# A change to a kernel

A Trainium2 kernel in raw Bass. Each change is traced through the code before it is run; then its result is given, and at the end why.

## The inputs

From the reference program:

~~~python
D_MODEL = 1024
BATCH = 1
SEQ = 512
DEPTH = 1
MEM_LEN = 256
RMS_EPS = 1e-6
RW_HEADS = 8
RW_HEAD_DIM = 64
RW_WIDTH = RW_HEADS * RW_HEAD_DIM
DECAY_LORA = 64
AAA_LORA = 64
LNX_EPS = 64e-5
L2_EPS = 1e-12
SW_HEADS = 8
SW_KV_HEADS = 2
SW_GROUP = SW_HEADS // SW_KV_HEADS
SW_HEAD_DIM = 64
SW_WIDTH = SW_HEADS * SW_HEAD_DIM
SW_KV_WIDTH = SW_KV_HEADS * SW_HEAD_DIM
WINDOW = 128
BLOCK = 128
ROPE_THETA = 10000.0
NEG_INF = -1e30
X_HEADS = 4
X_HEAD_DIM = 128
X_WIDTH = X_HEADS * X_HEAD_DIM
N_BRANCHES = 3
IN_SPLITS = (RW_WIDTH, RW_WIDTH, RW_WIDTH, DECAY_LORA, AAA_LORA, RW_WIDTH,
             SW_WIDTH, SW_KV_WIDTH, SW_KV_WIDTH, SW_WIDTH,
             X_WIDTH, X_WIDTH,
             N_BRANCHES * D_MODEL)
IN_WIDTH = sum(IN_SPLITS)
N_MEM = 256
A_HEADS = 8
HEAD_DIM = 64
A_WIDTH = A_HEADS * HEAD_DIM
IDX_HEADS = 4
IDX_DIM = 64
TOPK_MAX = 256
Q_BLOCK = 128
B_GROUPS = 8
B_WIDTH = D_MODEL - A_WIDTH
CONV_B_WIDTH = 31
MIX_WIDTH = A_WIDTH + B_WIDTH
D_FF = 2816
def setup_inputs(seed=0):
    out = dict(first_inputs(seed))
    for name, value in second_inputs(seed + 1).items():
        if name != "x":
            out[name + "_2"] = value
    return out
def setup_inputs(seed=0):
    import zlib
    import numpy as np
    out = dict(_drawn_inputs(seed))
    spreads = {}
    factors = {'mem_norm_g': 8.0,
     'w2': 3.443,
     'a0': 2.819,
     'k_k': 3.345,
     'lnx_g': 2.698,
     'lnx_b': 8.0,
     'q_norm_g': 8.0,
     'k_norm_g': 8.0,
     'sinks': 8.0,
     'xq_norm_g': 8.0,
     'xk_norm_g': 8.0,
     'norm_mix_g_2': 3.431,
     'conv_b_b_2': 3.574,
     'ln_b_g_2': 5.698,
     'ln_b_b_2': 7.142,
     'norm_cross_g_2': 8.0,
     'norm_mem_g_2': 8.0,
     'norm_ffn_g_2': 3.988,
     'ffn_conv_b_2': 6.032,
     'norm_final_g_2': 2.952}
    for name, (base, spread) in spreads.items():
        noise = np.random.default_rng([zlib.crc32(name.encode()), seed]).standard_normal(out[name].shape)
        drawn = base * np.exp(spread * noise) if base else spread * noise
        out[name] = __import__('jax').numpy.asarray(drawn.astype(out[name].dtype))
    for name, factor in factors.items():
        out[name] = (out[name] * factor).astype(out[name].dtype)
    return out
~~~

## The kernel

This version passes the check below. Parts that the changes do not touch are left out, as marked.

~~~python
import math
from contextlib import ExitStack
import numpy as np
import concourse.bass as bass
from concourse import mybir
P = 128
T = 512
NT = T // P
D = 1024
KD = D // P
M = 256
HD = 64
C = 64
# ... lines 14 to 36 left out
CST = {}
# ... lines 38 to 40 left out
    CST[_name] = (sum(n for _, n in CST.values()), _n)
NCST = sum(n for _, n in CST.values())
# ... lines 43 to 73 left out
    after = np.where(col > row, MASKED, 0.0)
# ... lines 75 to 78 left out
class Signal:
    def __init__(self, sem):
        self.sem, self.n = sem, 0
    def inc(self, ins):
        ins.then_inc(self.sem, 1)
        self.n += 1
def build(nc, xt, memt, mem2t, weights, cols_d, cst_d, wa2_d, pos_d, pos2_d, out_d):
# ... lines 86 to 90 left out
    ADD, SUB, MUL, MAX, MIN = ALU.add, ALU.subtract, ALU.mult, ALU.max, ALU.min
    with ExitStack() as ctx:
# ... lines 93 to 99 left out
        cst = sb("cst", [P, NCST])
# ... lines 101 to 104 left out
        tmp = sb("tmp", [P, 4, T])
# ... lines 106 to 109 left out
        def take(*shape):
            n = int(np.prod(shape))
            a = arena[:, top[0]:top[0] + n]
            top[0] += n
            assert top[0] <= ARENA, (top, shape)
            names = "abc"[:len(shape)]
            if len(shape) == 1:
                return a
            return a.rearrange(f"p ({' '.join(names)}) -> p {' '.join(names)}",
                               **{m: s for m, s in zip(names[1:], shape[1:])})
        ya, yb, yc = take(4, T), take(4, T), take(4, T)
        r, k, v = take(4, T), take(4, T), take(4, T)
        kk, bb = take(4, T), take(4, T)
# ... lines 123 to 138 left out
        gexp = sb("gexp", [P, 4, 8])
        end_attn = top[0]
# ... lines 141 to 153 stand in the diff
        partial = [sq[:, 0], sq[:, 1], sq[:, 2], sq[:, 3], trig[:, 0], trig[:, 1], late[:, 0], late[:, 1]]
        gn_sq = arena[:, arena2:arena2 + 4 * T].rearrange("p (a b) -> p a b", a=4)
        rwy = memq
# ... lines 157 to 196 left out
        def set_sums(name, n):
            if name == "front sets":
                at = (v, r)[n % 2]
            elif name == "gates":
                at = gate_sums
            elif name == "gates a":
                at = (bb, kk)[n % 2]
            else:
                at = wsum8[:, n % 2]
# ... lines 206 to 215 left out
        def con(name, i=0, n=P):
            o, m = CST[name]
            return cst[:, o + i * n:o + (i + 1) * n]
        def tok(t, n=P):
            return slice(t * n, (t + 1) * n)
# ... lines 221 to 226 left out
        v_done, v_read = signal("vbank_done"), signal("vbank_read")
        a_done, a_read = signal("abank_done"), signal("abank_read")
        o_done, o_read = signal("obank_done"), signal("obank_read")
# ... lines 230 to 236 left out
        th_ready, silu_done = signal("th_ready"), signal("silu_done")
        rope_done = signal("rope_done")
        bias_ready, exp_done, p_ready, pt_ready = (signal(n) for n in ("bias_ready", "exp_done", "p_ready", "pt_ready"))
        tm_ready, gram_ready, ml_ready, ml_free, wu_ready, state_ready, y_ready = (signal(n) for n in (
            "tm_ready", "gram_ready", "ml_ready", "ml_free", "wu_ready", "state_ready", "y_ready"))
        xx_ready, xt_ready = signal("xx_ready"), signal("xt_ready")
        mn_ready, av_ready = signal("mn_ready"), signal("av_ready")
# ... lines 244 to 278 left out
        GATE_SETS = len(GATES)
        GATE_PAIRS = 7 + 2 + 2
# ... lines 281 to 304 left out
        FILL1 = stage_groups("attention fill", "gates")
        CROSSKV = [(who, n or KD) for who, n in stage_groups("cross kv", "conv norm")]
        GATED = [("dve", 4), ("dve", 4), ("dve", 4), ("act", 2), ("dve", 4), ("dve", 4)] * GATE_SETS
# ... lines 308 to 336 left out
        CHUNKS = []
# ... lines 338 to 357 left out
        for g, (_, n) in enumerate(groups):
# ... lines 359 to 366 left out
        for m, (_, a, b, at) in enumerate(CHUNKS):
# ... lines 368 to 396 left out
        def window_jobs():
            jobs = []
            for b in range(NT):
                k0 = max(b - 1, 0) * P
                nk = (b + 1) * P - k0
                for kv in range(2):
                    for u_ in range(2):
# ... lines 404 to 410 left out
                        jobs.append((nk, HD ** -0.5, score, mask, cols[:, head:head + 3:2], pv,
                                     lambda o, rows=rows: o[rows, 0:2 * P].rearrange("p (i t) -> p i t", i=2),
                                     yb[rows, pairs, tok(b)], yb[rows, pairs, tok(b)]))
            return jobs
        def memory_jobs():
            jobs = []
            for hd in range(4):
                for j in range(2):
# ... lines 419 to 421 left out
                    dst = yc[:, hd, tok(j, 2 * P)]
                    jobs.append((M, P ** -0.5, score, None, None, pv, lambda o: o[:, 0:2 * P], dst, dst))
            return jobs
        def sparse_jobs():
            jobs = []
            for b in range(NT):
# ... lines 428 to 430 left out
                for p0 in range(0, 4, n):
                    for u_ in range(2):
                        rows, pairs = slice(64 * u_, 64 * u_ + 64), slice(p0, p0 + n)
# ... lines 434 to 436 left out
                        jobs.append((nk, HD ** -0.5, score, mask, None, pv,
                                     lambda o, rows=rows, n=n: o[rows, 0:n * P].rearrange("p (i t) -> p i t", i=n),
# ... lines 439 to 462 left out
        LAST_HALVES = [(KD - 2, slice(0, HT)), (KD - 1, slice(HT, T)), (KD - 2, slice(HT, T)), (KD - 1, slice(0, HT))]
        SCALED_BY_POOL = (6, 7)
        MEM_ORDER = (4, 5, 6, 7, 0, 1, 2, 3)
        v_of_jobs = []
        P_BEFORE = 8 + 16
        O_BEFORE = P_BEFORE + (2 + 5 + 2) * 2 * NT
        KK_AT = 8
        KK_TILES = {9: (0, 1, 2), 10: (3,)}
        TANH_AT = (11, 17, 20, 23)
        KEYS_AT = (13, 18, 21, 24)
        APPLY_AT = (15, 19, 22, 25)
        MIXED = [(lwa, 12)] + [(k[:, i, :], 4 + i) for i in range(4)] + [
            (dst[:, i, :], m + i) for i in range(4) for dst, m in ((r, 0), (v, 8))]
# ... lines 476 to 485 left out
        def _(pe):
            mm = nc.tensor.matmul
# ... lines 488 to 536 left out
                    def product(o, lhs, rhs):
                        for k in range(4):
                            last = mm(o, lhs(k), rhs(k), start=k == 0, stop=k == 3)
                        return last
# ... lines 541 to 577 left out
                def product(o, lhs, rhs):
                    for k in range(4):
                        last = mm(o, lhs(k), rhs(k), start=k == 0, stop=k == 3)
                    return last
# ... lines 582 to 634 left out
                def product(o, lhs, rhs, ends=False):
                    for k in range(4):
                        last = mm(o, lhs(k), rhs(k), start=k == 0, stop=k == 3)
                        if ends and k == 3:
                            end_group(last)
                        if k % 2:
                            yield
# ... lines 642 to 676 left out
            def fill(work, pairs=1):
                for _ in range(pairs):
                    next(work, None)
# ... lines 680 to 714 left out
            def take_bank(kind):
                b0, done, read = rings[kind]
                n = state[kind]
                state[kind] += 1
                if n >= 2:
                    pe.wait_ge(read.sem, n - 1)
                return bank[b0 + n % 2]
            def take_pair(kind):
                _, _, read = rings[kind]
                n = state[kind]
                state[kind] += 2
                if n:
                    pe.wait_ge(read.sem, n)
                return {"v": vpair, "a": apair, "o": opair}[kind]
# ... lines 729 to 860 left out
            inject[KK_AT].append(lambda: norm_sums(con("head_ones"), 4, 1))
            pe.wait_ge(wa2_in.sem, 16)
            attention(memory_jobs() + window_jobs(), work, inject=inject, first=8)
            finish(work)
# ... lines 865 to 1012 stand in the diff
                    pe.wait_ge(o_read.sem, state["o"])
                for c in range(2):
# ... lines 1015 to 1022 left out
                    for hd in range(8):
                        i, p0 = hd // 2, 64 * (hd % 2)
# ... lines 1025 to 1027 left out
                    if cc < 7:
                        o = take_bank("v")
                        for hd in range(8):
                            i, p0 = hd // 2, 64 * (hd % 2)
                            last = mm(o[p0:p0 + 64, i * HD:(i + 1) * HD], MT[p0:p0 + 64, c, i * HD:(i + 1) * HD],
# ... lines 1033 to 1039 stand in the diff
                single("v", con("head_ones"), rwy[:, i, :])
                fill(last_fill)
            fill(last_fill)
            pe.wait_ge(v_read.sem, state["v"])
# ... lines 1044 to 1061 left out
            pe.wait_ge(v_read.sem, state["v"])
            pe.wait_ge(o_read.sem, state["o"])
# ... lines 1064 to 1076 left out
            for t in range(SEL):
                nk = (2 + t) * P
                for hd in range(4):
                    p0 = 64 * (hd % 2)
# ... lines 1081 to 1111 left out
            pe.wait_ge(o_read.sem, state["o"])
            pe.wait_ge(v_read.sem, state["v"])
# ... lines 1114 to 1148 left out
            fast_stage("cross o", oc, lambda: pe.wait_ge(o_read.sem, state["o"] - 2), lambda: pe.wait_ge(o_read.sem, state["o"]))
# ... lines 1150 to 1163 left out
                def product(o, lhs, rhs):
                    for c in range(4):
                        last = mm(o, lhs(c), rhs(c), start=c == 0, stop=c == 3)
                    return last
# ... lines 1168 to 1188 left out
                def product(o, lhs, rhs, opens=False, closes=False):
                    for c in range(nk):
                        k = k0 + c
                        last = mm(o, lhs(c), rhs(k), start=opens and k == 0, stop=closes and k == HF - 1)
                    return last
# ... lines 1194 to 1223 left out
        def _(act):
# ... lines 1225 to 1235 left out
            def do(ins, sig=act_chain):
                sig.inc(ins)
                act.wait_ge(sig.sem, sig.n)
            def do_at(ins, sig, count):
                ins.then_inc(sig.sem, 1)
# ... lines 1241 to 1246 left out
            def a_in():
                st["a"] += 1
                act.wait_ge(a_done.sem, st["a"])
                return bank[4 + (st["a"] - 1) % 2]
# ... lines 1251 to 1276 left out
            def silu_in(dst):
                o = dense_in()
                n = st["th"]
                if n >= 2:
                    act.wait_ge(silu_done.sem, n - 1)
# ... lines 1282 to 1301 left out
            def read_through(reading, stage_, pairs):
                while reading["done"] < through(stage_, pairs):
                    if stage_[reading["done"]][0] == "act":
                        reading["todo"].pop(0)()
                    reading["done"] += 1
            def attention(jobs, stage_=(), todo=(), fills=even_fills, before={}, first=99, outputs=False):
# ... lines 1308 to 1311 left out
                for i in range(n + 3 if outputs else n + 2):
# ... lines 1313 to 1315 left out
                    if outputs and 1 <= i <= n:
# ... lines 1317 to 1321 left out
                        for u_ in range(U):
                            pb = bufs["att"][0][:, s, u_ * nk:(u_ + 1) * nk]
                            ins = fn(pb, pb, ACT.Copy, scale=small[:, s, 8 + u_:9 + u_])
# ... lines 1325 to 1328 left out
                    if i < n:
# ... lines 1330 to 1335 left out
                        if mask is None:
                            act.wait_ge(v_done.sem, v_of[i] + 1)
# ... lines 1338 to 1344 left out
                    if 2 <= i <= n + 1:
# ... lines 1346 to 1348 left out
                        if outputs and i >= 4:
                            act.wait_ge(o_done.sem, o_base + i - 3 + paired_with(i - 4, first))
                        elif st["pt"] > 2:
                            act.wait_ge(o_done.sem, st["pt"] - 2 + (i >= 4 and paired_with(i - 4, first)))
# ... lines 1353 to 1356 left out
                    for j in taken_in(i + 1, n, first) if outputs else ():
                        view, dst = jobs[j][6:8]
                        st["o"] += 1
                        act.wait_ge(o_done.sem, st["o"] + paired_with(j, first))
                        do_at(fn(dst, view(bank[6 + (st["o"] - 1) % 2]), ACT.Copy), o_read, st["o"])
                read_through(reading, stage_, 4 * len(stage_))
            def a_read_inc(n=1):
                act.sem_inc(a_read.sem, n)
                a_read.n += n
            def a_pair():
                st["a"] += 2
                act.wait_ge(a_done.sem, st["a"])
                return apair
            def token_rows(dst):
# ... lines 1371 to 1379 stand in the diff
            nc.scalar.preload_act_table_set("natural_log_exp_and_others")
            act.wait_ge(cols_in.sem, 16)
# ... lines 1382 to 1385 left out
            act.dma_start(cst[:, P:NCST], cst_d[:, P:NCST]).then_inc(cst_in.sem, 16)
# ... lines 1387 to 1411 left out
            def silu_of(n):
                if n >= 2:
                    act.wait_ge(silu_done.sem, n - 1)
# ... lines 1415 to 1465 left out
            act.wait_ge(head_done.sem, 4)
            act.wait_ge(silu_done.sem, 12)
# ... lines 1468 to 1502 stand in the diff
            norms([rwy[:, i, :] for i in range(4)], 1, 1.0 / HD, col("eps_lnx"))
            bufs["lo"] = sq
# ... lines 1505 to 1645 left out
        def _(dve):
# ... lines 1647 to 1656 left out
            def do(ins, sig=dve_chain):
                sig.inc(ins)
                dve.wait_ge(sig.sem, sig.n)
            def signal_now(sig):
                dve.sem_inc(sig.sem, 1)
                sig.n += 1
            def tt(out, a, b, op, sig=dve_chain):
                do(V.tensor_tensor(out, a, b, op), sig)
# ... lines 1665 to 1670 left out
            def copy(out, a, sig=dve_chain):
                do(V.tensor_copy(out, a), sig)
            def v_in(later=0):
                st["v"] += 1
                dve.wait_ge(v_done.sem, st["v"] + later)
                return bank[2 + (st["v"] - 1) % 2]
# ... lines 1677 to 1681 left out
            def read_through(reading, stage_, pairs):
                while reading["done"] < through(stage_, pairs):
                    f = reading["todo"].pop(0)
                    if f is not None:
                        f()
                    reading["done"] += 1
# ... lines 1688 to 1710 left out
            def angles(src, name, sig, which, raw_=tmp[:, 0], out=trig, parts=(0, 1)):
                if 0 in parts:
                    dve.wait_ge(src.sem, 16)
# ... lines 1714 to 1778 left out
            def attention(jobs, stage_=(), todo=(), fills=even_fills, after={}, first=99, outputs=True, later={}):
# ... lines 1780 to 1804 left out
                for i in range(n + 4):
# ... lines 1806 to 1826 left out
                    for j in taken_in(i, n, first):
# ... lines 1828 to 1833 left out
                        dve.wait_ge(o_done.sem, st["o"] + paired_with(j, first))
# ... lines 1835 to 1888 left out
            def fast_weights(name, n, parts=range(4)):
                g = start[name] + n * (6 if name == "gates" else 1)
                if n >= 2 and name != "gates":
                    dve.wait_ge(dense_done.sem, g - 1)
                a, b = (panel(group_panel(g) + i) for i in range(2))
                a11, a12, a21, a22 = a[:, 0:4], a[:, 4:8], b[:, 0:4], b[:, 4:8]
                out = [o.rearrange("p (a b) -> p a b", a=4) for o in set_sums(name, n)]
                for i in parts:
                    l, r_, op = ((a21, a22, ADD), (out[0], a11, SUB), (a11, a21, SUB), (a12, out[1], SUB))[i]
                    tt(out[i], l, r_, op, wsum_ready)
# ... lines 1899 to 1966 left out
                do(V.tensor_tensor_scan(E[1], con("restart", 0, T), E[0], 0.0, MUL, ADD))
# ... lines 1968 to 1999 left out
            after[12] = lambda: dve.wait_ge(silu_done.sem, 8)
            shifted(0)
            dve.wait_ge(silu_done.sem, 4)
# ... lines 2003 to 2033 left out
                    tt(partial[j], partial[j], tmp[:, 2], ADD)
# ... lines 2035 to 2047 stand in the diff
                return vpair
            def o_pair():
                st["o"] += 2
                dve.wait_ge(o_done.sem, st["o"])
                return opair
            def o_single():
# ... lines 2054 to 2126 stand in the diff
                    if cc:
                        o = v_in()
                        ys = rwy[:, :, tok(cc, C)]
                        tt(ys, ys, o[:, 0:4 * C].rearrange("p (i t) -> p i t", i=4), ADD, v_read)
                        if cc < 7:
                            o = v_in()
                            tt(tmp[:, 2, 0:4 * HD], o[:, 0:4 * HD], NN[:, c], ADD, v_read)
                            src = tmp[:, 2, 0:4 * HD]
# ... lines 2135 to 2141 stand in the diff
            for i in range(4):
                o = v_in()
                stt(rwy[:, i, :], o[:, :], -1.0 / HD, rwy[:, i, :], MUL, ADD, v_read)
                signal_now(lnx_ready)
# ... lines 2146 to 2162 left out
            def fast_operand(src, k, n=1):
                def part(k_, late):
# ... lines 2165 to 2468 left out
        def _(pool):
            G = nc.gpsimd
            def do(ins, sig=pool_chain):
                sig.inc(ins)
                pool.wait_ge(sig.sem, sig.n)
            dst = [y[:, n] for y in (yc, yb, ya) for n in range(4)]
            for n in range(12):
                pool.wait_ge(th_ready.sem, n + 1)
                if n < 4:
                    do(G.tensor_scalar(thz[:, n % 2], thz[:, n % 2], 0.5, 0.5, MUL, ADD))
                else:
                    do(G.tensor_scalar(thz[:, n % 2], thz[:, n % 2], 1.0, None, ADD))
# ... lines 2481 to 2494 stand in the diff
            pool.dma_start(mem2_raw, mem2t).then_inc(mem2_in.sem, 16)
            pool.wait_ge(u_zero.sem, 1)
# ... lines 2497 to 2585 left out
    for name, src in (("q_g", "q_norm_g"), ("k_g", "k_norm_g")):
# ... lines 2587 to 2616 left out
~~~

## The check

Each version is built for the chip and then run in the instruction-level simulator with its race detector on. The run must end, and the outputs must be finite and agree with the reference within bounds. A version can fail by a data race, a semaphore race, a deadlock, NaN or inf, wrong values, a read of memory that it has not written, or a refusal by the build. The simulator fills memory that was never written with NaN and refuses most reads of bytes that still belong to an earlier tile.

## Change 1, to the kernel above

~~~diff
--- before.py
+++ after.py
@@ -141,13 +141,16 @@
         top[0] = arena2
         bT, kT, vT = take(T), take(T), take(T)
         aT = take(8, P)
-        RB, RK = take(T), take(T)
-        AK = take(4, C)
-        AB, XX, XT, YT = take(4, C), take(4, C), take(4, C), take(4, C)
-        ML = take(5, 4, C)
-        WU = take(4, P)
+        RB = take(8, P)
+        RK = tmp[:, 1:4:2, :]
+        AK = take(8, C)
+        WU = take(8, P)
+        pair_of_chunks = WU.rearrange("p a b -> p (a b)")
+        AB, XX = (pair_of_chunks[:, i * 8 * C:(i + 1) * 8 * C].rearrange("p (a b) -> p a b", a=8) for i in range(2))
+        XT, YT = take(8, C), take(8, C)
+        ML = take(2, 8, C)
         MT, NN = take(2, 4 * HD), take(2, 4 * HD)
-        St = take(2, 4 * HD)
+        St = cst[:, CST["restart"][0]:CST["restart"][0] + 8 * HD].rearrange("p (a b) -> p a b", a=2)
         late = take(2, T)
         gate_sums, gate_out = take(4, T), take(2, T)
         top[0] = max(top[0], end_attn)
@@ -865,148 +868,141 @@
             ybs, ycs = ([y[:, c, :] for c in range(4)] for y in (yb, yc))
             work = gate_stream(ybs, ycs)
             gates_from = state["o"]
-            n_ml = n_xx = 0
+            n_ml = 0
             pe.wait_ge(head_done.sem, 4)
+            heads = [(2 * i + b, i, 64 * b, 4 * b + i) for i in range(4) for b in range(2)]
             for t in range(NT):
-                for hb in range(2):
-                    it = 2 * t + hb
-                    heads = [(4 * hb + j, (4 * hb + j) // 2, 64 * (j % 2)) for j in range(4)]
-                    def gram(o, slot_, lhs, rhs):
-                        done = []
-                        for j, (hd, i, p0) in enumerate(heads):
-                            at = (2 * slot_ + j // 2) * P
-                            done.append(mm(o[:, j % 2, at:at + P], lhs[p0:p0 + 64, i, tok(t)], rhs[p0:p0 + 64, i, tok(t)],
-                                           start=True, stop=True))
-                        return done[2:]
-                    def chunk_gram(o, slot_, lhs, rhs):
-                        done = []
-                        for j, (hd, i, p0) in enumerate(heads):
-                            at = (2 * slot_ + j // 2) * C
+                def gram(o, lhs, rhs):
+                    last = [None, None]
+                    for hd, i, p0, _ in heads:
+                        last[hd % 2] = mm(o[:, hd % 2, tok(i)], lhs[p0:p0 + 64, i, tok(t)], rhs[p0:p0 + 64, i, tok(t)],
+                                          start=True, stop=True)
+                    return last
+                def chunk_gram(o, slot_, lhs, rhs):
+                    last = [None, None]
+                    for hd, i, p0, _ in heads:
+                        at = (4 * slot_ + i) * C
+                        for c in range(2):
+                            cols_ = tok(2 * t + c, C)
+                            last[hd % 2] = mm(o[64 * c:64 * c + 64, hd % 2, at:at + C], lhs[p0:p0 + 64, i, cols_],
+                                              rhs[p0:p0 + 64, i, cols_], start=True, stop=True)
+                    return last
+                def crossed_gram(o, lhs, rhs):
+                    for hd, i, p0, _ in heads:
+                        if hd % 2:
                             for c in range(2):
                                 cols_ = tok(2 * t + c, C)
-                                last = mm(o[64 * c:64 * c + 64, j % 2, at:at + C], lhs[p0:p0 + 64, i, cols_], rhs[p0:p0 + 64, i, cols_],
-                                          start=True, stop=True)
-                            done.append(last)
-                        return done[2:]
-                    def crossed_gram(o, lhs, rhs):
-                        done = []
-                        for j, (hd, i, p0) in enumerate(heads[2:]):
-                            for c in range(2):
-                                cols_ = tok(2 * t + c, C)
-                                last = mm(o[64 - 64 * c:128 - 64 * c, j, 4 * C:5 * C], lhs[p0:p0 + 64, i, cols_], rhs[p0:p0 + 64, i, cols_],
-                                          start=True, stop=True)
-                            done.append(last)
-                        return done
-                    def quad_products(o, lhs, rhs, crossed_in, crossed_out, n=C):
-                        last = [None, None]
-                        for a in range(2):
-                            for c in range(2):
-                                for g in range(2):
-                                    k0, m0 = 64 * (c ^ g if crossed_in else c), 64 * (c ^ g if crossed_out else c)
-                                    last[g] = mm(o[m0:m0 + 64, g, a * n:(a + 1) * n], lhs[k0:k0 + 64, 2 * g + a, :],
-                                                 rhs[k0:k0 + 64, 2 * g + a, :], start=True, stop=True)
-                        return last
-                    def chunk_products(o, lhs, rhs, n=C):
-                        for j in range(4):
-                            for c in range(2):
-                                rows = slice(64 * c, 64 * c + 64)
-                                last = mm(o[rows, j * n:(j + 1) * n], lhs[rows, j, :], rhs[rows, j, :], start=True, stop=True)
-                        return last
-                    o = take_pair("o")
-                    chunk_gram(o, 0, k, kk)
-                    for last in gram(o, 1, bb, r):
-                        o_done.inc(last)
-                    o = take_pair("v")
-                    chunk_gram(o, 0, bb, kk)
-                    chunk_gram(o, 1, kk, bb)
-                    for last in crossed_gram(o, bb, kk):
-                        v_done.inc(last)
-                    def transposed(src):
-                        o = take_bank("a")
-                        for i in range(4):
-                            last = nc.tensor.transpose(o[:, tok(i)], src[:, i, tok(t)], con("ident"))
+                                last = mm(o[64 - 64 * c:128 - 64 * c, 1, (4 + i) * C:(5 + i) * C], lhs[p0:p0 + 64, i, cols_],
+                                          rhs[p0:p0 + 64, i, cols_], start=True, stop=True)
+                    return last
+                def quad_products(o, lhs, rhs, crossed_in, crossed_out, n=C):
+                    last = [None, None]
+                    for i in range(4):
+                        for c in range(2):
+                            for b in range(2):
+                                k0, m0 = 64 * (c ^ b if crossed_in else c), 64 * (c ^ b if crossed_out else c)
+                                last[b] = mm(o[m0:m0 + 64, b, i * n:(i + 1) * n], lhs[k0:k0 + 64, 4 * b + i, :],
+                                             rhs(b, i)[k0:k0 + 64, :], start=True, stop=True)
+                    return last
+                def chunk_products(o, lhs, rhs):
+                    for j in range(8):
+                        for c in range(2):
+                            rows = slice(64 * c, 64 * c + 64)
+                            last = mm(o[rows, tok(j, C)], lhs[rows, j, :], rhs[rows, j, :], start=True, stop=True)
+                    return last
+                def of(buf):
+                    return lambda b, i: buf[:, 4 * b + i, :]
+                def transposed(src):
+                    o = take_bank("a")
+                    for i in range(4):
+                        last = nc.tensor.transpose(o[:, tok(i)], src[:, i, tok(t)], con("ident"))
+                    a_done.inc(last)
+                o = take_pair("v")
+                v_done.inc(chunk_gram(o, 0, bb, kk)[0])
+                v_done.inc(crossed_gram(o, bb, kk))
+                o = take_pair("o")
+                for last in gram(o, bb, r):
+                    o_done.inc(last)
+                if t == 0:
+                    pe.wait_ge(o_read.sem, gates_from)
+                fill(work, 4)
+                o = take_pair("v")
+                chunk_gram(o, 0, kk, bb)
+                for last in chunk_gram(o, 1, k, kk):
+                    v_done.inc(last)
+                transposed(kk)
+                transposed(v)
+                fill(work, 4)
+                for l in range(1, 6):
+                    n_ml += 1
+                    pe.wait_ge(ml_ready.sem, n_ml)
+                    pe.wait_ge(xx_ready.sem, n_ml)
+                    o = take_pair("a")
+                    for last in quad_products(o, ML[:, n_ml % 2], of(XX), False, True):
                         a_done.inc(last)
-                    if it == 0:
-                        pe.wait_ge(o_read.sem, gates_from)
-                    fill(work, 2)
-                    if hb == 0:
-                        transposed(kk)
-                        transposed(v)
-                    fill(work, 2)
-                    for l in range(1, 6):
-                        n_ml += 1
-                        pe.wait_ge(ml_ready.sem, n_ml)
-                        pe.wait_ge(xx_ready.sem, n_xx + 1)
-                        n_xx += 1
+                    fill(work, 2 if l < 5 else 4)
+                    if l == 1:
+                        pe.wait_ge(gram_ready.sem, 3 * t + 2)
+                        pe.wait_ge(tm_ready.sem, 4 * t + 2)
                         o = take_pair("a")
-                        for last in quad_products(o, ML[:, n_ml % 5], XX, False, True):
+                        for last in quad_products(o, AK, lambda b, i: vT[:, tok(2 * i + b, HD)], False, True):
                             a_done.inc(last)
-                        fill(work, 1 if l < 5 else 2)
-                        if l == 1:
-                            pe.wait_ge(gram_ready.sem, 3 * it + 2)
-                            pe.wait_ge(tm_ready.sem, 4 * t + 2)
-                            o = take_pair("a")
-                            vh = vT[:, 4 * hb * HD:4 * (hb + 1) * HD].rearrange("p (h d) -> p h d", h=4)
-                            for last in quad_products(o, AK, vh, False, True):
-                                a_done.inc(last)
-                        pe.wait_ge(y_ready.sem, n_ml)
-                        pe.wait_ge(xt_ready.sem, n_ml + it)
-                        if l < 5:
-                            o = take_pair("v")
-                            for last in quad_products(o, XT, YT, True, False):
-                                v_done.inc(last)
-                        o = take_bank("o")
-                        o_done.inc(chunk_products(o, YT, XT))
-                        if hb == 0 and l in (2, 3):
-                            transposed(bb if l == 2 else k)
-                        if l < 5:
-                            fill(work)
-                        if l == 5:
-                            o = take_pair("v")
-                            for last in gram(o, 0, k, r):
-                                v_done.inc(last)
-                    fill(work, 2)
-                    pe.wait_ge(xt_ready.sem, n_ml + it + 1)
-                    pe.wait_ge(av_ready.sem, it + 1)
-                    o = take_pair("a")
-                    for last in quad_products(o, XT, aT[:, 4 * hb:4 * hb + 4, :], True, False, P):
-                        a_done.inc(last)
-                    fill(work, 2)
-                    pe.wait_ge(wu_ready.sem, it + 1)
-                    pe.wait_ge(gram_ready.sem, 3 * it + 3)
-                    o = take_bank("v")
-                    for j, (hd, i, p0) in enumerate(heads):
-                        last = mm(o[p0:p0 + 64, (j // 2) * P:(j // 2 + 1) * P], WU[:, j, 0:HD], RB[:, tok(j)], start=True, stop=True)
-                    v_done.inc(last)
-                    o = take_bank("v")
-                    for j, (hd, i, p0) in enumerate(heads):
-                        ov = o[p0:p0 + 64, (j // 2) * P:(j // 2 + 1) * P]
-                        mm(ov, WU[:, j, HD:P], RB[:, tok(j)], start=True, stop=False)
-                        last = mm(ov, vT[:, tok(hd, HD)], RK[:, tok(j)], start=False, stop=True)
-                    v_done.inc(last)
-                    pe.wait_ge(tm_ready.sem, 4 * (t + 1))
-                    o = take_pair("o")
-                    last = [None, None]
-                    for a in range(2):
-                        for c in range(2):
-                            cr = slice(64 * c, 64 * c + 64)
-                            for j in (2 * a, 2 * a + 1):
-                                hd, _, p0 = heads[j]
-                                last[c] = mm(o[p0:p0 + 64, c, tok(a, HD)], WU[cr, j, 0:HD], bT[cr, tok(hd, HD)], start=True, stop=True)
-                    for ins in last:
-                        o_done.inc(ins)
-                    o = take_pair("v")
-                    for a in range(2):
-                        for c in range(2):
-                            cr = slice(64 * c, 64 * c + 64)
-                            for j in (2 * a, 2 * a + 1):
-                                hd, _, p0 = heads[j]
-                                mm(o[p0:p0 + 64, c, tok(a, HD)], bT[cr, tok(hd, HD)], WU[cr, j, HD:P], start=True, stop=False)
-                                last[c] = mm(o[p0:p0 + 64, c, tok(a, HD)], kT[cr, tok(hd, HD)], vT[cr, tok(hd, HD)], start=False, stop=True)
-                    for ins in last:
-                        v_done.inc(ins)
-                    fill(work, 2 if hb and 0 < t < NT - 1 else 4)
-                pe.wait_ge(mn_ready.sem, 2 * (t + 1))
+                    pe.wait_ge(y_ready.sem, n_ml)
+                    pe.wait_ge(xt_ready.sem, n_ml + t)
+                    if l < 5:
+                        o = take_pair("v")
+                        for last in quad_products(o, XT, of(YT), True, False):
+                            v_done.inc(last)
+                    o = take_bank("o")
+                    o_done.inc(chunk_products(o, YT, XT))
+                    if l in (2, 3):
+                        transposed(bb if l == 2 else k)
+                    if l < 5:
+                        fill(work, 2)
+                    else:
+                        o = take_pair("v")
+                        for last in gram(o, k, r):
+                            v_done.inc(last)
+                fill(work, 4)
+                pe.wait_ge(xt_ready.sem, n_ml + t + 1)
+                pe.wait_ge(av_ready.sem, t + 1)
+                o = take_pair("a")
+                for last in quad_products(o, XT, of(aT), True, False, P):
+                    a_done.inc(last)
+                fill(work, 4)
+                pe.wait_ge(wu_ready.sem, t + 1)
+                pe.wait_ge(gram_ready.sem, 3 * t + 3)
+                o = take_bank("v")
+                for hd, i, p0, at in heads:
+                    last = mm(o[p0:p0 + 64, tok(i)], WU[:, at, 0:HD], RB[:, at, :], start=True, stop=True)
+                v_done.inc(last)
+                o = take_bank("v")
+                for hd, i, p0, at in heads:
+                    ov = o[p0:p0 + 64, tok(i)]
+                    mm(ov, WU[:, at, HD:P], RB[:, at, :], start=True, stop=False)
+                    last = mm(ov, vT[:, tok(hd, HD)], RK[:, hd % 2, tok(i)], start=False, stop=True)
+                v_done.inc(last)
+                pe.wait_ge(tm_ready.sem, 4 * (t + 1))
+                o = take_pair("o")
+                last = [None, None]
+                for i in range(4):
+                    for c in range(2):
+                        cr = slice(64 * c, 64 * c + 64)
+                        for hd, _, p0, at in heads[2 * i:2 * i + 2]:
+                            last[c] = mm(o[p0:p0 + 64, c, tok(i, HD)], WU[cr, at, 0:HD], bT[cr, tok(hd, HD)], start=True, stop=True)
+                for ins in last:
+                    o_done.inc(ins)
+                o = take_pair("v")
+                for i in range(4):
+                    for c in range(2):
+                        cr = slice(64 * c, 64 * c + 64)
+                        for hd, _, p0, at in heads[2 * i:2 * i + 2]:
+                            mm(o[p0:p0 + 64, c, tok(i, HD)], bT[cr, tok(hd, HD)], WU[cr, at, HD:P], start=True, stop=False)
+                            last[c] = mm(o[p0:p0 + 64, c, tok(i, HD)], kT[cr, tok(hd, HD)], vT[cr, tok(hd, HD)], start=False, stop=True)
+                for ins in last:
+                    v_done.inc(ins)
+                fill(work, 4 if 0 < t < NT - 1 else 8)
+                pe.wait_ge(mn_ready.sem, t + 1)
                 if t == NT - 1:
                     finish(work)
                     last_fill = plain_sets("gates a", 4)
@@ -1033,7 +1029,7 @@
                                       s[p0:p0 + 64, i * HD:(i + 1) * HD], start=True, stop=True)
                         v_done.inc(last)
                     if c == 0 and t < NT - 1:
-                        fill(work, 2)
+                        fill(work, 4)
             fill(last_fill)
             for i in range(4):
                 pe.wait_ge(lnx_ready.sem, 1)
@@ -1371,9 +1367,9 @@
                 do(fn(dst, a_in()[:, :], ACT.Copy), tm_ready)
                 a_read_inc()
             def crossed(dst, src):
-                do(fn(dst[:, :, 0], src[:, :, 0], ACT.Copy))
-                do(fn(dst[0:64, :, 1], src[64:128, :, 1], ACT.Copy))
-                do(fn(dst[64:128, :, 1], src[0:64, :, 1], ACT.Copy), tm_ready)
+                do(fn(dst[:, 0:4], src[:, :, 0], ACT.Copy))
+                do(fn(dst[0:64, 4:8], src[64:128, :, 1], ACT.Copy))
+                do(fn(dst[64:128, 4:8], src[0:64, :, 1], ACT.Copy), tm_ready)
             act.dma_start(cols[:, :], cols_d).then_inc(cols_in.sem, 16)
             act.dma_start(mem[:, 0:4], memt[:, 0:4]).then_inc(mem_in.sem, 16)
             act.dma_start(cst[:, 0:P], cst_d[:, 0:P]).then_inc(ones_in.sem, 16)
@@ -1468,35 +1464,29 @@
             reading = {"done": 0, "todo": [gate] * GATE_SETS}
             act.wait_ge(o_read.sem, 24)
             for t in range(NT):
-                for hb in range(2):
-                    it = 2 * t + hb
-                    read_through(reading, GATED, GATE_PAIRS * it)
-                    if hb == 0:
-                        if t:
-                            act.wait_ge(mn_ready.sem, 2 * t)
-                        o = a_in()
-                        crossed(aT.rearrange("p (b g j) d -> p b g j d", b=2, g=2)[:, :, :, :, 0:HD],
-                                o[:, :].rearrange("p (b g j d) -> p b g j d", b=2, g=2, j=2))
-                        a_read_inc()
-                        token_rows(vT)
-                    for l in range(1, 6):
+                read_through(reading, GATED, 2 * GATE_PAIRS * t)
+                if t:
+                    act.wait_ge(mn_ready.sem, t)
+                o = a_in()
+                crossed(aT[:, :, 0:HD], o[:, :].rearrange("p (i b d) -> p i b d", i=4, b=2))
+                a_read_inc()
+                token_rows(vT)
+                for l in range(1, 6):
+                    o = a_pair()
+                    do(fn(YT.rearrange("p (b i) t -> p b (i t)", b=2), o[:, :, 0:4 * C], ACT.Copy), y_ready)
+                    a_read_inc(2)
+                    if l == 1:
                         o = a_pair()
-                        do(fn(YT.rearrange("p (g j) t -> p g (j t)", g=2), o[:, :, 0:2 * C], ACT.Copy), y_ready)
+                        do(fn(aT.rearrange("p (b i) d -> p b i d", b=2)[:, :, :, HD:P],
+                              o[:, :, 0:4 * HD].rearrange("p b (i d) -> p b i d", i=4), ACT.Copy), av_ready)
                         a_read_inc(2)
-                        if l == 1:
-                            o = a_pair()
-                            do(fn(aT[:, 4 * hb:4 * hb + 4, HD:P].rearrange("p (g j) d -> p g j d", g=2),
-                                  o[:, :, 0:2 * HD].rearrange("p g (j d) -> p g j d", j=2), ACT.Copy), av_ready)
-                            a_read_inc(2)
-                        if hb == 0 and l in (2, 3):
-                            token_rows(bT if l == 2 else kT)
-                        read_through(reading, GATED, GATE_PAIRS * it + 1 + l)
-                    o = a_pair()
-                    if it:
-                        act.wait_ge(mn_ready.sem, it)
-                    do(fn(WU.rearrange("p (g j) d -> p g (j d)", g=2), o[:, :, 0:2 * P], ACT.Copy), wu_ready)
-                    a_read_inc(2)
-                    read_through(reading, GATED, GATE_PAIRS * it + 7)
+                    if l in (2, 3):
+                        token_rows(bT if l == 2 else kT)
+                    read_through(reading, GATED, 2 * (GATE_PAIRS * t + 1 + l))
+                o = a_pair()
+                do(fn(WU.rearrange("p (b i) d -> p b (i d)", b=2), o[:, :, :], ACT.Copy), wu_ready)
+                a_read_inc(2)
+                read_through(reading, GATED, 2 * (GATE_PAIRS * t + 7))
             read_through(reading, GATED, GATE_PAIRS * GATE_SETS)
             act.wait_ge(lnx_ready.sem, 5)
             bufs["lo"] = gn_sq
@@ -2035,13 +2025,6 @@
             reading = {"done": 0, "todo": [f for n in range(GATE_SETS) for f in (
                 first_quarter, second_quarter, third_quarter, last_quarter,
                 lambda n=n: gated(n, 0), lambda n=n: gated(n, 1))]}
-            b22 = [P, 2, 2, P]
-            def mask4(a):
-                return a.unsqueeze(1).unsqueeze(1).broadcast_to(b22)
-            def f4(a):
-                return a.rearrange("p (j b t) -> p b j t", j=2, b=2)
-            def product(o, slot_):
-                return o[:, :, 2 * slot_ * P:2 * (slot_ + 1) * P].rearrange("p b (j t) -> p b j t", j=2)
             def v_pair():
                 st["v"] += 2
                 dve.wait_ge(v_done.sem, st["v"])
@@ -2054,73 +2037,74 @@
                 st["o"] += 1
                 dve.wait_ge(o_done.sem, st["o"])
                 return bank[6 + (st["o"] - 1) % 2]
-            incl = mask4(con("inclT"))
-            def chunk4(name, i=0):
-                return con(name, i, C).unsqueeze(1).unsqueeze(1).broadcast_to([P, 2, 2, C])
-            def g4(a):
-                return a.rearrange("p (j b) t -> p b j t", b=2)
+            def each_head(name, n, i=0):
+                return con(name, i, n).unsqueeze(1).broadcast_to([P, 8, n])
+            def by_bank(a):
+                return a.rearrange("p (b i) t -> p b i t", b=2)
+            def mask_by_bank(name, i=0):
+                return con(name, i, C).unsqueeze(1).unsqueeze(1).broadcast_to([P, 2, 4, C])
             def chunk_product(o, slot_):
-                return o[:, :, 2 * slot_ * C:2 * (slot_ + 1) * C].rearrange("p b (j t) -> p b j t", j=2)
-            def crossed_product(o):
-                return o.rearrange("p b (j s t) -> p b j s t", j=2, s=4)[:, :, :, 0, :]
-            masked = tmp[:, 0, 0:4 * C].rearrange("p (j t) -> p j t", j=4)
+                return o[:, :, 4 * slot_ * C:4 * (slot_ + 1) * C].rearrange("p b (i t) -> p b i t", i=4)
+            masked = tmp[:, 0].rearrange("p (j t) -> p j t", j=8)
             for t in range(NT):
-                for hb in range(2):
-                    it = 2 * t + hb
-                    read_through(reading, GATED, GATE_PAIRS * it)
-                    o = v_pair()
-                    if it:
-                        dve.wait_ge(ml_ready.sem, 5 * it)
-                    tt(g4(AB), chunk_product(o, 0), chunk4("strictC"), MUL, gram_ready)
-                    if it:
-                        dve.wait_ge(wu_ready.sem, it)
-                    tt(g4(masked), chunk_product(o, 1), chunk4("level0"), MUL)
-                    tt(g4(XX), g4(masked), chunk4("ident64"), ADD, xx_ready)
-                    tt(g4(masked), crossed_product(o), chunk4("levelT", 0), MUL, v_read)
-                    signal_now(v_read)
-                    tt(g4(XT), g4(masked), chunk4("ident64"), ADD, xt_ready)
-                    if it == 0:
-                        dve.wait_ge(silu_done.sem, 12)
-                        fast_weights("gates", 0, (0, 1))
-                    o = o_pair()
-                    tt(g4(AK), chunk_product(o, 0), chunk4("strictC"), MUL, gram_ready)
-                    tt(f4(RB), product(o, 1), incl, MUL, o_read)
+                read_through(reading, GATED, 2 * GATE_PAIRS * t)
+                o = v_pair()
+                if t:
+                    dve.wait_ge(ml_ready.sem, 5 * t)
+                tt(by_bank(AB), chunk_product(o, 0), mask_by_bank("strictC"), MUL, gram_ready)
+                for b, part in enumerate((o[:, 0, 0:4 * C], o[:, 1, 4 * C:8 * C])):
+                    tt(masked[:, 4 * b:4 * b + 4], part.rearrange("p (i t) -> p i t", i=4),
+                       con("levelT", 0, C).unsqueeze(1).broadcast_to([P, 4, C]), MUL, v_read)
+                if t:
+                    dve.wait_ge(wu_ready.sem, t)
+                tt(XT, masked, each_head("ident64", C), ADD, xt_ready)
+                if t == 0:
+                    dve.wait_ge(silu_done.sem, 12)
+                    fast_weights("gates", 0, (0, 1))
+                o = v_pair()
+                tt(by_bank(masked), chunk_product(o, 0), mask_by_bank("level0"), MUL)
+                tt(XX, masked, each_head("ident64", C), ADD, xx_ready)
+                tt(by_bank(AK), chunk_product(o, 1), mask_by_bank("strictC"), MUL, gram_ready)
+                signal_now(v_read)
+                signal_now(v_read)
+                o = o_pair()
+                tt(RB, o.rearrange("p b (i t) -> p (b i) t", i=4), each_head("inclT", P), MUL, o_read)
+                signal_now(o_read)
+                if t == 0:
+                    fast_weights("gates", 0, (2, 3))
+                read_through(reading, GATED, 2 * (GATE_PAIRS * t + 2))
+                for l in range(1, 6):
+                    if l < 5:
+                        o = v_pair()
+                        xx2 = XX.rearrange("p (b i) t -> p b (i t)", b=2)
+                        tt(xx2, xx2, o[:, :, 0:4 * C], ADD, xx_ready)
+                        signal_now(v_read)
+                        signal_now(v_read)
+                    o = o_single()
+                    tt(XT, XT, o.rearrange("p (j t) -> p j t", j=8), ADD, xt_ready)
                     signal_now(o_read)
-                    for l in range(1, 6):
-                        if l < 5:
-                            o = v_pair()
-                            xx2 = XX.rearrange("p (g j) t -> p g (j t)", g=2)
-                            tt(xx2, xx2, o[:, :, 0:2 * C], ADD, xx_ready)
-                            signal_now(v_read)
-                            signal_now(v_read)
-                        o = o_single()
-                        tt(XT, XT, o[:, 0:4 * C].rearrange("p (j t) -> p j t", j=4), ADD, xt_ready)
-                        signal_now(o_read)
-                        if it == 0 and l == 1:
-                            fast_weights("gates", 0, (2, 3))
-                        if l == 5:
-                            o = v_pair()
-                            tt(f4(RK), product(o, 0), incl, MUL, gram_ready)
-                            signal_now(v_read)
-                            signal_now(v_read)
-                        read_through(reading, GATED, GATE_PAIRS * it + 2 + l)
-                    rs = r[:, 2 * hb:2 * hb + 2, tok(t)]
-                    o = v_in()
-                    tt(rs, rs, o[:, 0:2 * P].rearrange("p (i t) -> p i t", i=2), ADD, v_read)
-                    o = v_in()
-                    copy(rwy[:, 2 * hb:2 * hb + 2, tok(t)], o[:, 0:2 * P].rearrange("p (i t) -> p i t", i=2), v_read)
-                    o = o_pair()
-                    eye64 = con("ident64", 0, HD).unsqueeze(1).unsqueeze(1).broadcast_to([P, 2, 2, HD])
-                    heads_of_hb = slice(2 * hb * HD, 2 * (hb + 1) * HD)
-                    tt(MT[:, :, heads_of_hb].rearrange("p c (j d) -> p c j d", j=2),
-                       o[:, :, 0:2 * HD].rearrange("p c (j d) -> p c j d", j=2), eye64, ADD, o_read)
-                    signal_now(o_read)
-                    o = v_pair()
-                    copy(NN[:, :, heads_of_hb], o[:, :, 0:2 * HD], v_read)
-                    signal_now(v_read)
-                    signal_now(mn_ready)
-                    if hb == 0 or t == NT - 1:
-                        read_through(reading, GATED, GATE_PAIRS * it + 9)
+                    if l == 5:
+                        o = v_pair()
+                        tt(RK.rearrange("p b (i t) -> p b i t", i=4), o.rearrange("p b (i t) -> p b i t", i=4),
+                           con("inclT").unsqueeze(1).unsqueeze(1).broadcast_to([P, 2, 4, P]), MUL, gram_ready)
+                        signal_now(v_read)
+                        signal_now(v_read)
+                    read_through(reading, GATED, 2 * (GATE_PAIRS * t + 2 + l))
+                read_through(reading, GATED, 2 * GATE_PAIRS * t + 17)
+                rs = r[:, :, tok(t)]
+                o = v_in()
+                tt(rs, rs, o.rearrange("p (i t) -> p i t", i=4), ADD, v_read)
+                o = v_in()
+                copy(rwy[:, :, tok(t)], o.rearrange("p (i t) -> p i t", i=4), v_read)
+                o = o_pair()
+                tt(MT.rearrange("p c (i d) -> p c i d", i=4), o[:, :, 0:4 * HD].rearrange("p c (i d) -> p c i d", i=4),
+                   con("ident64", 0, HD).unsqueeze(1).unsqueeze(1).broadcast_to([P, 2, 4, HD]), ADD, o_read)
+                signal_now(o_read)
+                o = v_pair()
+                copy(NN, o[:, :, 0:4 * HD], v_read)
+                signal_now(v_read)
+                signal_now(mn_ready)
+                read_through(reading, GATED, 2 * GATE_PAIRS * t + (20 if t == NT - 1 else 18))
                 for c in range(2):
                     cc = 2 * t + c
                     src = NN[:, c]
@@ -2135,7 +2119,6 @@
                     if cc < 7:
                         tt(St[:, (cc + 1) % 2].rearrange("p (i d) -> p i d", i=4), src.rearrange("p (i d) -> p i d", i=4),
                            gexp[:, :, cc:cc + 1].broadcast_to([P, 4, HD]), MUL, state_ready)
-                read_through(reading, GATED, GATE_PAIRS * (2 * t + 1) + 9)
             read_through(reading, GATED, GATE_PAIRS * GATE_SETS)
             signal_now(lnx_ready)
             fast_weights("gates a", 0)
@@ -2481,14 +2464,13 @@
                 do(G.tensor_tensor(dst[n], dst[n], thz[:, n % 2], MUL), silu_done)
             n = 0
             for t in range(NT):
-                for hb in range(2):
-                    pool.wait_ge(gram_ready.sem, 3 * (2 * t + hb) + 1)
-                    for l in range(1, 6):
-                        n += 1
-                        if n > 5:
-                            pool.wait_ge(y_ready.sem, n - 5)
-                        lev = con("levelT", l, C).unsqueeze(1).broadcast_to([P, 4, C])
-                        do(G.tensor_tensor(ML[:, n % 5], AB, lev, MUL), ml_ready)
+                pool.wait_ge(gram_ready.sem, 3 * t + 1)
+                for l in range(1, 6):
+                    n += 1
+                    if n > 2:
+                        pool.wait_ge(y_ready.sem, n - 2)
+                    lev = con("levelT", l, C).unsqueeze(1).broadcast_to([P, 8, C])
+                    do(G.tensor_tensor(ML[:, n % 2], AB, lev, MUL), ml_ready)
             pool.wait_ge(dense_done.sem, start["gates a"])
             pool.wait_ge(lnx_ready.sem, 1)
             pool.dma_start(pos2_raw.bitcast(i32), pos2_d).then_inc(pos2_in.sem, 16)
~~~

### Trace

1. Hunks in order.
 - Buffers: `RB` becomes [P,8,128]. `RK` moves to `tmp` slots 1 and 3. `AK`, `XT`, `YT` become 8 heads wide. `AB` and `XX` become the two halves of `WU`. `ML` shrinks to 2 slots. `St` moves onto the `restart` columns of `cst`.
 - PE: the `hb` loop goes, with one pass per `t` over 8 heads; v, a and o banks, their semaphores and the fills change.
 - PE: the fill inside the chunk loop goes from 2 to 4.
 - ACT: `crossed` gets new shapes, and the scan loop now writes `YT`, `aT`, `WU` in one pass per `t`.
 - DVE: new views and masks, new `mn_ready` and read positions; the trailing read is removed.
 - Pool: one pass per `t`, with `ML[:, n % 2]`.

2. Arena space. Old `RB` to `St`: 512+512+256+4·256+1280+512+1024+512 = 5632 floats. New: 1024+512+1024+512+512+1024+1024 = 5632. `late` and `gate_sums` keep their offsets, and `gn_sq` still covers `bT,kT,vT` and half of `aT`. Nothing grows.

3. `St` on `restart`: 8·64 = 512 columns, the width that `con("restart", 0, T)` reads. The shown reader is the DVE scan, earlier on the queue that writes `St`, and `do` waits after it. The name has no other printed use; any use in the left-out lines cannot be seen.

4. `WU` over `AB`/`XX`: can ACT write `WU` while Pool reads `AB` or PE reads `XX`? ACT waits on `a_done` for the `XT`·`aT` product. Before it, PE waited `ml_ready` 5t+5 (Pool finished all five reads of `AB`) and issued the last `XX` matmul; the Trainium skill's TensorE page says matmuls complete in program order. DVE's last `XX` write is behind `xx_ready` 5t+5. Both halves are ordered.
 In the other direction, for t=1 DVE writes `AB` before `wait_ge(wu_ready.sem, t)`. But in t=0 it already waited `v_pair` for the NN product, PE's last reader of `WU`, and that reader itself waited `wu_ready` 1. Closed.

5. Counts.
 - `xt_ready` gives 1+5 per t. PE asks n_ml+t: t=0,l=1 → 1; t=1,l=3 → 9 = 6+3; t=3,l=5 → 23. The final ask n_ml+t+1 is 24 = 6·4 at t=3.
 - `xx_ready`: 1+4 per t, asked n_ml; at t=3,l=5 it is 20.
 - `gram_ready`: `AB`, `AK`, `RK` give 3t+1, +2, +3, matching Pool and PE.
 - `tm_ready`: crossed, vT, bT, kT make 4 per t.
 - `mn_ready` is one per t; ACT waits t, PE t+1. The removed ACT wait before `WU` is covered by the wait on `mn_ready` at the start of the same t.

6. `ML` with two slots: Pool writes n once `y_ready` ≥ n-2. `y_ready` n-2 follows `a_done` of the product that read slot (n-2)%2 = n%2. At n=3 it waits 1, at n=20 it waits 18. PE reads `ML[:, n_ml % 2]`, the same index. Safe.

7. `YT`, `XT`, `XX` overwrites. ACT rewrites `YT` at l+1 after `a_done` of a matmul issued after all reads of `YT` at l. DVE rewrites `XT` after `o_done` of `chunk_products`, the last `XT` reader of that level. `XT` at t waits `wu_ready` t, behind the `XT`·`aT` product. `XX` at l is rewritten after `v_done`, later on PE than its read. All closed.

8. Layout. Index `at = 4b+i`, head 2i+b. The grams put parity b in bank b and pair i at column i, so `by_bank` and `o.rearrange("p b (i t) -> p (b i) t")` give 4b+i. `crossed_gram` writes bank 1, columns 4C:8C, with rows swapped; DVE takes `o[:, 0, 0:4 * C]` and `o[:, 1, 4 * C:8 * C]` into the matching halves of `masked`.
 With b=1 crossed, `ML`·`XX` writes swapped `YT`; `YT`·`XT` stays swapped; `XT`·`YT` with crossed_in gives normal `XX`; `AK`·v writes swapped `aT`; `crossed` swaps the b=1 rows into `aT[4:8]`; `XT`·`aT` gives normal `WU`. It agrees throughout. `RK[:, hd % 2, tok(i)]` matches its write.

9. PSUM. Is a bank × quadrant written by two row tiles? In `quad_products`, for a fixed bank b, m0 and k0 are both fixed by c, so different row tiles have different quadrants. Grams use row 64b for bank b; `crossed_gram` uses only row 64, in bank 1. `MT` and `NN` products use row c for bank c. No clash. The accumulations (`WU` then `vT`) are adjacent matmuls, so no other `start` clears their bits in between.
 First v pair: the first increment rides the last bank 0 matmul, the second the last `crossed_gram`; `v_pair` needs both. The two `masked` operations each raise `v_read`, the first with bank 1 unread; PE's next use is `take_pair`, which needs all of them. o has five singles and two pairs, so parity turns odd; pairs wait for every read, and the pair's first `o_read` comes after the single `RB` operation has read both banks.

10. Consumption order. PE a: kk, v, pair, AK pair, pair, bb, pair, k, pairs. ACT takes the same order. DVE: v pair, v pair, o pair, then per level v pair and o single; PE issues these with o before the second v pair, and no wait makes that circular: PE's second v pair needs only the `masked` reads, and DVE's later `o_pair` is already issued.
 At t=0 `fill(work, 4)` precedes the second v pair, while DVE has only parts (0,1) of the weights. Can that stall? The earlier code ran five fills (2+2+1) before the level-1 o product that released parts (2,3); four is within that. Parts (2,3) now come right after `RB`, with no PE work left to wait for. Closed.

11. Gate groups. In the old code 22 fills stood against 11 read units per `it`, so two fills make a unit. New: 44 fills, 22 units per t, group ends 4,8,12,14,18,22. PE reaches 4 before the levels, 6..14 over them, 16, 18, then 22.
 With a two-bank ring, a middle trip: group 2 starts past 8 and needs group 0, read at +4. Group 3 past 12, in l=4, needs group 1, read after l=2. Group 4 past 14, in l=5, needs group 2, read after l=4. Group 5 past 18 needs group 3, read by DVE in `last_quarter`. The next set past 22 needs group 4, read by DVE at +18 after `mn_ready`, before the chunk loop. The next set's weights are asked for with `gated(n, 1)` still unread; where they are formed is left out. The +17 and the +20 add no group. No cycle appears.

12. `RK` in `tmp` slots 1 and 3, `masked` in slot 0, the chunk loop and the printed gate line `tmp[:, 2]` in slot 2. DVE runs `first_quarter`, `second_quarter` and `third_quarter` between the `RK` write and PE's read; their bodies are left out, so a use of slot 1 or 3 cannot be excluded. No printed line after the loop begins touches them.

13. Legality. DVE operands have at most three free dims ([2,4,64], [2,4,128]) and one PSUM input each; Pool touches only SBUF; `WU` takes [P,2,512], one bank per b. `MT` writes wait for the old `MT` products through the chunk loop's `v_in`.

14. Weighing: no fault is met. The riskiest new access is ACT's `WU` write over `AB`/`XX`, closed by `pe.wait_ge(ml_ready.sem, n_ml)` and the ordered `a_done`. The remaining doubt is unseen use of `tmp` slots 1 and 3 or of `restart`, and where the next gate set's weights are formed. A pass is forecast.

Verdict before the run: it passes the check (chance of passing: 80 in 100).

### Result

The version deadlocked.

~~~text
DeadlockException: Deadlock detected!
simulate(): machine quiescent with 9 timeline(s) still parked — deadlock:
  Core 0: ACT waits for PE, PE waits for ACT.
  Core 0: ACT is stuck at I-7677 (Activation, kernel.py:1350): obank_done (Sem123) is 62 and must be >= 98. PE I-4162 (Matmult, kernel.py:775) would add 1, but comes 10 instructions after I-4149, where PE is stuck; 29 more instructions would add to it. What has yet to be added would bring it only to 92.
  Core 0: PE is stuck at I-4149 (EventSemaphore, just before kernel.py:793): p_ready (Sem147) is 28 and must be >= 29. ACT I-7689 (Activation, kernel.py:1320) would add 1, but comes 7 instructions after I-7677, where ACT is stuck; 27 more instructions would add to it.
  Core 0: SP is stuck at I-13886 (DMACopy, kernel.py:2511): dense_done (Sem116) is 119 and must be >= 120. PE I-4175 (Matmult, kernel.py:518) would add 1, but comes 22 instructions after I-4149, where PE is stuck; 54 more instructions would add to it.
  Core 0: PL is stuck at I-13623 (EventSemaphore, just before kernel.py:2496): scale_ready (Sem180) is 0 and must be >= 1. ACT I-8427 (Activation, kernel.py:1634) would add 1, but comes 427 instructions after I-7677, where ACT is stuck.
  Core 0: DVE is stuck at I-11223 (Reciprocal, kernel.py:1837): exp_done (Sem146) is 29 and must be >= 30. ACT I-7694 (Activat
~~~

## Trying a fix

ACT at line 1350 waits in `attention(..., outputs=True)` for `obank_done` >= 98, but it is 62 and all increments still to come reach only 92. The wait is `o_base + i - 3 + paired_with(i - 4, first)`; `o_base` likely comes from `O_BEFORE = P_BEFORE + (2 + 5 + 2) * 2 * NT` = 24 + 72 = 96, and 98 is 96 + 1 + 1 at i = 4. The change dropped the `hb` loop, so PE raises `o_done` by 2 + 5 + 2 once per `t`, 36 in all. The base is 60, and the wait should be for 62, already reached. PE behind `p_ready` 29, and DVE, Pool and SP, follow from ACT. `O_BEFORE` must count one pass per `t`; correcting that constant serves every reader of it. `P_BEFORE` precedes the loop and stays. No other printed count keeps the old factor.

~~~diff
--- before.py
+++ after.py
@@ -469,5 +469,5 @@
         v_of_jobs = []
         P_BEFORE = 8 + 16
-        O_BEFORE = P_BEFORE + (2 + 5 + 2) * 2 * NT
+        O_BEFORE = P_BEFORE + (2 + 5 + 2) * NT
         KK_AT = 8
         KK_TILES = {9: (0, 1, 2), 10: (3,)}
~~~

With `O_BEFORE` at 60, the wait asks for 62, exactly the value reached, so ACT can go on to raise `p_ready` and `exp_done`. Both 96 and 60 are even, so bank choice by parity is unchanged. The v and a rings also take an even number per `t`. The remaining risk is a similar fixed count in a left-out line, or wrong values later from `tmp` or `restart`, which this early stop hid. A pass is likely. Chance of passing: 86 in 100.

The patched version passed the check.

The run confirms that the lower base cures the deadlock; the patched version was not run on a chip. It gives up nothing of the merge and adds no order. That `o_base` takes its value from `O_BEFORE` rested on left-out lines, and the pass bears it out. The forecast's "The v and a rings also take an even number per `t`" holds for a, 18. For v, 18 before the chunk loop, the loop's `v_in` calls add 2, 4, 4 and 3, since at `cc` 0 there are none, so the total is odd at the last `t` and the forecast's sentence fails there. The change left the chunk loop's `v_in` calls as they were.

## Why change 1 failed

The rule, from the code's own waits, is that an absolute semaphore target must cover the increments up to the awaited result, and must not exceed those that can come while the waiter is held; a target above every increment that can come is never met. Before the change the constant's factor 2 matched the two `hb` passes per `t`, so these waits were right. The Trainium skill's hang page names unsatisfiable semaphore waits as a cause of hangs, so a chip would hang too (not run).

The trace in hindsight. Step 5 went wrong by omission. It recounted `xt_ready`, `xx_ready`, `gram_ready`, `tm_ready` and `mn_ready`, all used inside the rewritten loop, but never asked which later waits hold a constant for the number of `o_done` increments the loop makes.

Step 9 even counted "five singles and two pairs" per `t`, the very terms that stand in the untouched `O_BEFORE`, and used them only for bank parity.

Step 10 checked only order within the scan and its fills, and step 14 listed the remaining doubts as `tmp`, `restart` and gate weights, leaving this constant out. Recounts of the space and semaphore totals in steps 2 and 5, and of the 44 fills per `t` in step 11, agree with the code. Step 11's group ends do not fit its units: `GATED` lists 22 for a set, while the closing `read_through(reading, GATED, GATE_PAIRS * GATE_SETS)` allots a set 11, so 22 units per `t` are likely two sets and the ends 4 to 22 count half units (`through` is not printed). The reported deadlock does not come from this.

To carry over. When a change merges loop passes and so alters how many times a semaphore is raised, multiply out every unchanged constant that encodes that total, such as `O_BEFORE`, and compare it with the new count for waits after the loop.
